# A change to a kernel

A Trainium2 kernel in raw Bass. Each change is traced through the code before it is run; then its result is given, and at the end why.

## The inputs

From the reference program:

~~~python
D_MODEL = 1024
BATCH = 1
SEQ = 256
DEPTH = 2
HEAD_DIM = 64
ROPE_THETA = 10000.0
NORM_EPS = 1e-6
Q_BLOCK = 128
NEG_INF = -1e30
NSA_Q_HEADS = 8
NSA_KV_HEADS = 2
NSA_GROUP = NSA_Q_HEADS // NSA_KV_HEADS
N_BRANCH = 3
CMP_LEN = 32
CMP_STRIDE = 16
CMP_HIDDEN = 256
SLC_LEN = 64
SLC_TOPN = 16
WIN_LEN = 512
FORCE_BONUS = 1e4
DIL_PAIRS = ((128, 1), (512, 4), (2048, 16))
DIL_N_GROUPS = len(DIL_PAIRS)
DIL_HEADS_PER_GROUP = 4
DIL_SLOT_HEADS = DIL_N_GROUPS * DIL_HEADS_PER_GROUP
DIL_MAX_WINDOW = max(w for w, _ in DIL_PAIRS)
SB_HEADS = D_MODEL // HEAD_DIM
D_FF = 2816
CONV_WIDTH = 3
NSA_Q_COLS = NSA_Q_HEADS * HEAD_DIM
NSA_KV_COLS = 2 * N_BRANCH * NSA_KV_HEADS * HEAD_DIM
NSA_GATE_COLS = NSA_Q_HEADS * N_BRANCH
DIL_COLS = 3 * DIL_SLOT_HEADS * HEAD_DIM
EVEN_IN = NSA_Q_COLS + NSA_KV_COLS + NSA_GATE_COLS + DIL_COLS
EVEN_OUT = NSA_Q_HEADS * HEAD_DIM + DIL_HEADS_PER_GROUP * HEAD_DIM
ODD_IN = 3 * SB_HEADS * HEAD_DIM
ODD_OUT = SB_HEADS * HEAD_DIM
def setup_inputs(seed: int = 0) -> dict:
    key = jax.random.key(seed)
    ks = jax.random.split(key, 13)
    n_even = (DEPTH + 1) // 2
    n_odd = DEPTH // 2
    f32 = jnp.float32
    def w(k, shape, fan_in):
        return jax.random.normal(k, shape, f32) * fan_in ** -0.5
    return {
        'x': jax.random.normal(ks[0], (BATCH, SEQ, D_MODEL), f32),
        'norm_g': 1.0 + 0.05 * jax.random.normal(ks[1], (DEPTH, 4, D_MODEL), f32),
        'even_w_in': w(ks[2], (n_even, D_MODEL, EVEN_IN), D_MODEL),
        'even_w_out': w(ks[3], (n_even, EVEN_OUT, D_MODEL), EVEN_OUT),
        'cmp_pe': 0.02 * jax.random.normal(ks[4], (n_even, 2, CMP_LEN, HEAD_DIM), f32),
        'cmp_w1': w(ks[5], (n_even, 2, CMP_LEN * HEAD_DIM, CMP_HIDDEN), CMP_LEN * HEAD_DIM),
        'cmp_w2': w(ks[6], (n_even, 2, CMP_HIDDEN, HEAD_DIM), CMP_HIDDEN),
        'odd_w_in': w(ks[7], (n_odd, D_MODEL, ODD_IN), D_MODEL),
        'odd_w_out': w(ks[8], (n_odd, ODD_OUT, D_MODEL), ODD_OUT),
        'ffn_w_up': w(ks[9], (DEPTH, D_MODEL, 2 * D_FF), D_MODEL),
        'ffn_conv_w': w(ks[10], (DEPTH, CONV_WIDTH, 2 * D_FF), CONV_WIDTH),
        'ffn_conv_b': 0.02 * jax.random.normal(ks[11], (DEPTH, 2 * D_FF), f32),
        'ffn_w_down': w(ks[12], (DEPTH, D_FF, D_MODEL), D_FF),
    }
def setup_inputs(seed=0):
    import zlib
    import numpy as np
    out = dict(_drawn_inputs(seed))
    spreads = {}
    factors = {}
    for name, (base, spread) in spreads.items():
        noise = np.random.default_rng([zlib.crc32(name.encode()), seed]).standard_normal(out[name].shape)
        drawn = base * np.exp(spread * noise) if base else spread * noise
        out[name] = jnp.asarray(drawn.astype(out[name].dtype))
    for name, factor in factors.items():
        out[name] = (out[name] * factor).astype(out[name].dtype)
    return out
~~~

## The kernel

This version passes the check below. Parts that the changes do not touch are left out, as marked.

~~~python
from contextlib import ExitStack
import numpy as np
import concourse.bass as bass
from concourse import mybir
F32 = mybir.dt.float32
F32R = mybir.dt.float32r
BF16 = mybir.dt.bfloat16
U32 = mybir.dt.uint32
ALU = mybir.AluOpType
ACT = mybir.ActivationFunctionType
AX = mybir.AxisListType
P = 128
SEQ = 256
TT = SEQ // P
D = 1024
KT = D // P
HD = 64
EPS = 1e-6
NEG = -1e30
NSA_HEADS = 8
NSA_G = 2
NSA_PER = NSA_HEADS // NSA_G
BRANCH = 3
CMP_LEN = 32
CMP_STRIDE = 16
NC = (SEQ - CMP_LEN) // CMP_STRIDE + 1
# ... lines 27 to 29 left out
CMP_H = 256
CKT = CMP_LEN * HD // P
DIL = (1, 4, 16)
DIL_WINDOW = (128, 512, 2048)
NG = len(DIL)
SLOTS = 4
# ... lines 36 to 39 left out
SCALE = HD ** -0.5
BLK = 512
UNIT = 4 * BLK
RING = 4
LOOK = 2
UP_CHUNKS = 2 * FT * P // BLK
EVEN_KT = (NSA_HEADS + SLOTS) * HD // P
STAGES = [("in0", 7 * 2 + 4), ("out0", 2 * EVEN_KT // 4), ("up0", UP_CHUNKS * 2), ("down0", 2 * FT // 4),
          ("in1", 6 * 2), ("out1", 2 * KT // 4), ("up1", UP_CHUNKS * 2), ("down1", 2 * FT // 4)]
FIRST_UNIT = {}
NUNITS = 0
for _name, _n in STAGES:
    FIRST_UNIT[_name] = NUNITS
    NUNITS += _n
# ... lines 54 to 60 stand in the diff
        def sem(name):
            return ctx.enter_context(nc.semaphore(name))
        def sb(name, shape, dt=F32, c=ctx):
            return c.enter_context(nc.sbuf_tensor(name, shape, dt))
        h = sb("h", [P, TT, D])
        xn = sb("xn", [P, TT, D])
        xpair = sb("xpair", [P, KT, 2, SEQ], F32R)
        xhi, xlo = xpair[:, :, 0, :], xpair[:, :, 1, :]
        raw = sb("raw", [P, RING, UNIT])
        whi = sb("whi", [P, RING, UNIT], F32R)
        wlo = sb("wlo", [P, RING, UNIT], F32R)
        c_gpre = sb("c_gpre", [P, D])
        c_gpost = sb("c_gpost", [P, D])
        c_conv = sb("c_conv", [P, 2 * UP_CHUNKS * 4 * 4])
        c_rope = sb("c_rope", [P, 2, 2, TT, HD])
        c_ropec = sb("c_ropec", [2 * NC, 2, HD])
        c_cmask = sb("c_cmask", [P, 2, TT, NC])
        c_mask = sb("c_mask", [P, NG + 1, SEQ], BF16)
        c_identf = sb("c_identf", [P, P])
        c_identb = sb("c_identb", [P, P], BF16)
        c_tri = sb("c_tri", [P, 2, P])
        wg_parts = sb("wg_parts", [P, KT, 2 * CPAD], F32R)
        tri_r = wg_parts[:].rearrange("p k n -> p (k n)")[:, 0:2 * P].rearrange("p (a c) -> p a c", a=2)
        c_w2 = sb("c_w2", [P, 2, 2, HD])
        c_pe2 = sb("c_pe2", [P, 2, CKT])
# ... lines 86 to 91 stand in the diff
        qkT = sb("qkT", [P, 18, SEQ], F32, a)
        gates = sb("gates", [P, TT, NSA_HEADS * BRANCH], F32, a)
# ... lines 94 to 129 left out
        act_g = sb("act_g", [P, 2, 2, SEQ], F32, a)
        hidf = sb("hidf", [P, 2, 2, SEQ], F32, a)
# ... lines 132 to 146 stand in the diff
        post_sq, post_ms, post_rstd, post_yg, post_h = (
            sem(s) for s in ("post_sq", "post_ms", "post_rstd", "post_yg", "post_h"))
        in_free_act = sem("in_free_act")
        rope_parts, staged, turned, turned_out = sem("rope_parts"), sem("staged"), sem("turned"), sem("turned_out")
        wg_pad, wg_done, gate_ready, gate_out, gate_turned, gate_tanh, gate_done = (
            sem(s) for s in ("wg_pad", "wg_done", "gate_ready", "gate_out", "gate_turned", "gate_tanh", "gate_done"))
        x2_turned, x2_out, xb_pad, xb_sum, xb_hid, xb_split = (
            sem(s) for s in ("x2_turned", "x2_out", "xb_pad", "xb_sum", "xb_hid", "xb_split"))
        hid_out, hid_turned, hid_gelu, hid_spread = (
            sem(s) for s in ("hid_out", "hid_turned", "hid_gelu", "hid_spread"))
        cmp_ready, kc_prod, kc_rot, vc_out, kc_turned, kc_out = (
            sem(s) for s in ("cmp_ready", "kc_prod", "kc_rot", "vc_out", "kc_turned", "kc_out"))
# ... lines 159 to 179 left out
        ITEMS = [("dil", 2 * pair + e, t) for pair in range(SLOTS // 2) for t in reversed(range(TT)) for e in range(2)] + \
# ... lines 181 to 204 left out
        EVEN_END, ODD_END = ends(EVEN_STEPS, FIRST_UNIT["in0"]), ends(ODD_STEPS, FIRST_UNIT["in1"])
# ... lines 206 to 208 left out
        T_BANK = (4, 4, 4, 0)
        UP_BANK = (2, 6)
        def y_bank(p, t, c):
# ... lines 212 to 218 stand in the diff
            return slice(c * BLK, (c + 1) * BLK)
        def maps_of(n):
            return NG if ITEMS[n][0] == "dil" else 4
        def exps_until(n):
            return sum(1 if kind == "dil" else 4 for kind, _, _ in ITEMS[:n + 1])
        def coefs_until(n):
            return sum(1 if kind == "dil" else 2 for kind, _, _ in ITEMS[:n + 1])
        block = ctx.enter_context(nc.Block())
# ... lines 227 to 236 stand in the diff
                                     (tables_in, c_pe2[:], pe2), (late_in, c_w2[:], cmpw2),
                                     (late_in, c_ropec[:], ropec), (late_in, c_cmask[:], cmask),
                                     (late_in, c_rows[:], rows), (late_in, c_tri[:], tri), (late_in, c_conv[:], convw)):
                sp.dma_start(dst, src).then_inc(signal, 16)
            rounds = (NUNITS - RING) // RING
            with sp.Fori(0, rounds) as i:
                for s in range(RING):
                    sp.wait_ge(lo_done, RING * i + (s + 1))
                    sp.dma_start(raw[:, s, :], weights[bass.ds(RING * i + (RING + s), 1)]
                                 .rearrange("u p n -> (u p) n")).then_inc(raw_in[s], 16)
            for u in range(RING + rounds * RING, NUNITS):
                sp.wait_ge(lo_done, u - RING + 1)
                sp.dma_start(raw[:, u % RING, :], weights[u]).then_inc(raw_in[u % RING], 16)
            for t in range(TT):
                for c in range(2):
                    sp.wait_ge(post_h, 2 * (3 * TT + t) + c + 1)
                    sp.dma_start(out[t * P:(t + 1) * P, colhalf(c)], h[:, t, colhalf(c)]).then_inc(out_done, 16)
            sp.wait_ge(out_done, 16 * 2 * TT)
        @block.scalar
        def _(act):
# ... lines 257 to 264 stand in the diff
                if wait_used:
                    act.wait_ge(unit_used, at[0] - (RING - 1))
# ... lines 267 to 275 stand in the diff
            def split_ahead(u):
# ... lines 277 to 288 stand in the diff
                squares(p, 0)
                post_squares(p - 1, 1)
                pre_his(p, 0)
                squares(p, 1)
                pre_his(p, 1)
                if p < 3:
# ... lines 295 to 301 stand in the diff
                    act.wait_ge(pre_tr, 2 * (p * TT + t) + c + 1)
                    act.copy(xhi[:, 4 * c:4 * c + 4, t * P:(t + 1) * P],
                             ps[:, T_BANK[p] + 2 * t + c, :].rearrange("p (k c) -> p k c", c=P)).then_inc(pre_hi, 1)
            def post_squares(p, part):
                order = Y_ORDER[p]
                cut = 2 if p == 0 else 3
                for c, t in order[:cut] if part == 0 else order[cut:]:
                    act.wait_ge(y_done[t], 2 * p + c + 1)
                    act.activation(xn[:, t, colhalf(c)], ps[:, y_bank(p, t, c), :], ACT.Square,
                                   scale=D ** -0.5, accum_out=meanh[:, 1, t, c:c + 1]).then_inc(post_sq, 1)
# ... lines 312 to 327 stand in the diff
                act.wait_ge(it_max, n + 1)
                if n >= 3:
                    act.wait_ge(it_turned, n - 2)
                if kind == "dil":
                    act.activation(probs[:, s, 0:NG * w].rearrange("p (m c) -> p m c", c=w),
                                   psh[:, o:o + NG, 0:w], ACT.Exp, bias=stat[:, v, 0:1],
                                   accum_out=stat[:, v, 4:5]).then_inc(it_exp, 1)
                else:
                    for m in range(4):
                        act.activation(probs[:, s, m * w:(m + 1) * w], psh[:, o + m, 0:w], ACT.Exp,
                                       bias=stat[:, v, m:m + 1], accum_out=stat[:, v, 4 + m:5 + m]).then_inc(it_exp, 1)
# ... lines 339 to 344 left out
            def tile_hi(tile):
                act.wait_ge(it_pv, TILE_DONE[tile])
                act.copy(xhi[:, tile, :], ps[:, 6 + tile % 2, 0:SEQ]).then_inc(ot_hi, 1)
            u = FIRST_UNIT["in0"]
            for step in EVEN_STEPS:
# ... lines 350 to 356 left out
                if step == ("unit", 0, 0):
                    act.wait_ge(wg_in, 16)
                    act.wait_ge(wg_pad, 1)
# ... lines 360 to 377 stand in the diff
                        v = psh[par * HD:(par + 1) * HD, 12:16, :].rearrange("p k (m two) -> p k m two", two=2)
                        act.copy(x2[par * HD:(par + 1) * HD, :, :], v[:, :, :, par]).then_inc(x2_out, 1)
                elif step == ("unit", 1, 1):
                    act.wait_ge(xb_sum, 4)
                    act.wait_ge(xb_pad, 1)
                    act.copy(xb_parts[:, :, :, 0:2 * NC], xbf[:].rearrange("p a (k n) -> p a k n", k=CKT)).then_inc(xb_hid, 1)
                elif step[0] == "turn":
# ... lines 385 to 387 left out
                    act.copy(qkT[:, 4 * (c - 1):4 * (c - 1) + n, :], psh[:, 8:8 + n, :]).then_inc(turned_out, 1)
                elif step == ("cmp1", 1, 1):
                    act.wait_ge(unit_used, EVEN_END["cmp1", 1])
                    act.copy(hid[:], ps[0:2 * CPAD, 6:8, 0:CMP_H]).then_inc(hid_out, 1)
                elif step == ("hidT",):
                    act.wait_ge(hid_turned, 1)
                    act.activation(hidT[:], ps[:, 6, 0:4 * 2 * NC].rearrange("p (k n) -> p k n", k=4),
                                   ACT.Gelu_apprx_tanh).then_inc(hid_gelu, 1)
# ... lines 396 to 402 stand in the diff
                    it_probs(0)
                    it_probs(1)
# ... lines 405 to 411 stand in the diff
                    tile_hi(TILE_OUT[n])
                if n + 2 < NI:
# ... lines 414 to 421 left out
            def ffn(layer):
                pre(2 * layer + 1)
                act.wait_ge(late_in, 16 * LATE)
                act.preload_act_table_set("gelu_apprx_tanh_and_others")
                u0, k0 = FIRST_UNIT[f"up{layer}"], layer * UP_CHUNKS
                def identities(par, at, cofs):
                    b0 = up_bank(layer, par)
# ... lines 429 to 434 left out
                    for bank in range(2):
                        if not first:
                            act.wait_ge(up_sum, 2 * (at - 1) + (2 * layer * (UP_CHUNKS - 1) + bank + 1))
                        for m in (2 * bank, 2 * bank + 1):
                            act.activation(conv[:, par, m, :], ps[:, b0 + m, 0:SEQ], ACT.Identity,
                                           scale=c_conv[:, bass.ds(cofs + (4 * m + 2), 1)],
# ... lines 441 to 522 left out
        def _(dve):
            def split(slot, at):
                dve.wait_ge(hi_done, at + 1)
                dve.tensor_tensor(wlo[:, slot, :], raw[:, slot, :], whi[:, slot, :].bitcast(F32),
# ... lines 527 to 533 stand in the diff
                    dve.wait_ge(hi_done, u + 1)
                    dve.wait_ge(first_lo, before + 1)
                dve.tensor_tensor(wlo[:, slot, uhalf(i)], raw[:, slot, uhalf(i)], whi[:, slot, uhalf(i)].bitcast(F32),
                                  ALU.subtract).then_inc(lo_done if i else first_lo, 1)
            def split_ahead(u):
                v = u + LOOK
                if v < NUNITS:
                    split(v % RING, v)
            def pre_ms_of(p, t):
                dve.wait_ge(pre_sq, 2 * (p * TT + t + 1))
# ... lines 544 to 550 stand in the diff
                                             c_gpre[:, colhalf(c)], ALU.mult, ALU.mult).then_inc(pre_xn, 1)
# ... lines 552 to 558 stand in the diff
            def post_gain(p, c, t):
                dve.wait_ge(post_sq, 4 * p + Y_ORDER[p].index((c, t)) + 1)
                dve.tensor_tensor(xn[:, t, colhalf(c)], ps[:, y_bank(p, t, c), :], c_gpost[:, colhalf(c)],
                                  ALU.mult).then_inc(post_yg, 1)
            def post_ms_of(p, t):
                dve.wait_ge(post_sq, 4 * p + Y_ORDER[p].index((1, t)) + 1)
                dve.tensor_scalar(ms[:, 1, t:t + 1], meanh[:, 1, t, 0:1], meanh[:, 1, t, 1:2], EPS, ALU.add,
# ... lines 566 to 572 left out
            def junction(p):
# ... lines 574 to 588 left out
                if p < 3:
                    pre_los(p + 1, 0)
# ... lines 591 to 606 stand in the diff
                if c >= 2:
                    dve.wait_ge(staged, TT * (c - 1))
                parts = {1: [(0, 8, 0)], 2: [(0, 8, 0)], 3: [(0, 4, 0), (4, 8, 1)], 4: [(0, 8, 1)], 5: [(0, 4, 1)]}[c]
                for t in range(TT):
                    src = ps[:, bank + t, :].rearrange("p (h d) -> p h d", d=HD)
# ... lines 612 to 625 left out
            for step in EVEN_STEPS:
# ... lines 627 to 632 left out
                if step == ("unit", 0, 0):
                    dve.wait_ge(wg_done, 1)
                    dve.tensor_tensor(wg_parts[:, :, CPAD:CPAD + NSA_HEADS * BRANCH], c_wg[:],
                                      wg_parts[:, :, 0:NSA_HEADS * BRANCH].bitcast(F32), ALU.subtract).then_inc(wg_done, 1)
                elif step[0] == "unit" and step[2] == 1 and 2 <= step[1] <= 5:
                    rotate(step[1])
# ... lines 639 to 644 stand in the diff
                    dve.tensor_tensor(xb_parts[:, :, :, CPAD:CPAD + 2 * NC], xbf[:].rearrange("p a (k n) -> p a k n", k=CKT),
                                      xb_parts[:, :, :, 0:2 * NC].bitcast(F32), ALU.subtract).then_inc(xb_split, 1)
                elif step == ("gateT",):
                    dve.wait_ge(gate_tanh, 1)
                    dve.tensor_scalar(gates[:], gates[:], 0.5, 0.5, ALU.mult, ALU.add).then_inc(gate_done, 1)
                elif step == ("x2T",):
# ... lines 651 to 660 left out
                elif step == ("hidT",):
                    dve.wait_ge(hid_gelu, 1)
                    dve.wait_ge(vc_zero, 1)
                    for k in range(2):
                        src = hidT[:, 2 + k, :].rearrange("p (g n) -> p g n", g=2)
# ... lines 666 to 669 left out
                elif step == ("cmp2",):
# ... lines 671 to 673 left out
                    src = ps[0:2 * NC, 7, 0:HD]
# ... lines 675 to 847 left out
            def sb_softplus(n, hd):
                sp = sb_sp[:, n % 3, hd]
# ... lines 850 to 859 left out
            for step in ODD_STEPS:
                if step[0] == "unit":
# ... lines 862 to 870 left out
                    if step[1] in ODD_TILE and step[2] == 1:
                        c = step[1]
                        dve.wait_ge(unit_used, ODD_END["unit", c])
                        b0 = 4 * (c % 2)
                        dve.tensor_scalar(qkT[:, ODD_TILE[c]:ODD_TILE[c] + 4, :], psh[:, b0:b0 + 4, :],
                                          SCALE if c % 2 else 1.0, None, ALU.mult).then_inc(turned_out, 1)
# ... lines 877 to 886 left out
            plain_stage("out1")
            junction(2)
# ... lines 889 to 896 stand in the diff
                ins = pool.memset(wg_parts[:, :, o + NSA_HEADS * BRANCH:o + CPAD].bitcast(F32), 0.0)
            ins.then_inc(wg_pad, 1)
            def power(p, which, t, ready, done):
                pool.wait_ge(ready, TT * p + t + 1)
# ... lines 901 to 908 stand in the diff
                ins = pool.memset(xb_parts[:, :, :, o:o + 2].bitcast(F32), 0.0)
            ins.then_inc(xb_pad, 1)
# ... lines 911 to 947 left out
            def sb_split(n, hd):
# ... lines 949 to 953 left out
                pool.tensor_tensor(sb_splo[:, n % 2, hd], sb_sp[:, n % 3, hd], sb_sphi[:, n % 2, hd].bitcast(F32),
                                   ALU.subtract).then_inc(sb_spl, 1)
# ... lines 956 to 959 left out
            ffn(1)
        @block.tensor
# ... lines 962 to 968 stand in the diff
            def three(out, s_hi, s_lo, m_hi, m_lo, start, stop, shared=False):
                pe.matmul(out, s_hi, m_hi, start=start, stop=False, skip_group_check=shared)
                pe.matmul(out, s_hi, m_lo, start=False, stop=False, skip_group_check=shared)
                return pe.matmul(out, s_lo, m_hi, start=False, stop=stop, skip_group_check=shared)
            def tile_block(slot, b, kt, ohi, olo, t, out, start, stop):
                cols, tok = slice(b * BLK, (b + 1) * BLK), slice(t * P, (t + 1) * P)
                return three(out, ohi[:, kt, tok], olo[:, kt, tok], whi[:, slot, cols], wlo[:, slot, cols], start, stop)
# ... lines 976 to 986 left out
            def channel_blocks(slot, par, half):
                for m in range(4):
                    for b in range(4):
                        kt = 4 * half + b
                        cols = slice(b * BLK + m * P, b * BLK + (m + 1) * P)
                        ins = three(psh[:, 4 * par + m, :], whi[:, slot, cols], wlo[:, slot, cols],
                                    xhi[:, kt, :], xlo[:, kt, :], kt == 0 and m % 2 == 0, kt == KT - 1, True)
                ins.then_inc(unit_used, 1)
            def channel_unit(u, par, half):
                pe.wait_ge(lo_done, u + 1)
                channel_blocks(u % RING, par, half)
            def first_units(u0, p, bank=0, tile_ready=None):
                def products(x, w, u, blocks, t):
                    for b in blocks:
                        kt = 4 * (u - u0) + b
                        ins = pe.matmul(ps[:, bank + t, :], x[:, kt, t * P:(t + 1) * P],
                                        w[:, u % RING, b * BLK:(b + 1) * BLK], start=kt == 0 and x is xhi and w is whi,
# ... lines 1004 to 1029 stand in the diff
                    ins = low(u0 + 1, t)
                    if t == TT - 1:
# ... lines 1032 to 1037 stand in the diff
                    c, kt, u, b = blk // kts, blk % kts, u0 + blk // 4, blk % 4
                    if b == 0 or blk == first:
                        pe.wait_ge(lo_done, u + 1)
                    if ready is not None and c == 0:
                        ready(kt, tiles)
                    for t in tiles:
                        ins = tile_block(u % RING, b, kt, ohi, olo, t, ps[:, y_bank(p, t, c), :], kt == 0, kt == kts - 1)
                        if kt == kts - 1:
                            ins.then_inc(y_done[t], 1)
                    if b == 3 and tiles[-1] == TT - 1:
                        if kt == kts - 1:
                            pe.wait_ge(y_done[TT - 1], 2 * p + c + 1)
                            pe.sem_inc(unit_used, 1)
                        else:
                            ins.then_inc(unit_used, 1)
            def out_proj(name, p, kts, ohi, olo, first, ready=None):
                tail = 2 * kts - 8
# ... lines 1055 to 1062 stand in the diff
                if n >= 2:
                    pe.wait_ge(it_exp, exps_until(n - 1))
                for g in range(NG):
                    for e in range(2):
                        hd = g * SLOTS + ITEMS[n + e][1]
                        rows = slice(HD * e, HD * e + HD)
# ... lines 1069 to 1077 left out
            def nsa_qk(n):
                _, j, t = ITEMS[n]
                o, w = s_half(n), P * (t + 1)
                tok = slice(t * P, (t + 1) * P)
# ... lines 1082 to 1084 left out
                for g in range(NSA_G):
                    rows = slice(g * HD, (g + 1) * HD)
# ... lines 1087 to 1126 left out
            def dil_values(n):
                t = ITEMS[n][2]
                o = tile_out(n, n + 1)
                for m in range(NG):
                    for kt in range(t + 1):
                        k = m * (t + 1) + kt
                        for e in range(2):
                            v0 = V_DIL + (m * SLOTS + ITEMS[n + e][1]) * HD
# ... lines 1135 to 1138 left out
            def nsa_values(n):
                _, j, t = ITEMS[n]
# ... lines 1141 to 1143 left out
                for br in range(2):
                    for kt in range(t + 1):
                        for g in range(NSA_G):
                            k, v0 = (2 * g + br) * (t + 1) + kt, (V_SLC, V_WIN)[br] + g * HD
# ... lines 1148 to 1152 left out
            for step in EVEN_STEPS:
# ... lines 1154 to 1156 left out
                if step[0] == "unit":
                    c, half = step[1:]
                    if c >= 2 and half == 0:
                        if c == 2:
                            pe.wait_ge(in_free_act, 1)
# ... lines 1162 to 1167 left out
                            pe.wait_ge(cs_step, 1)
                            in_unit(u, 6, half)
# ... lines 1170 to 1176 stand in the diff
                    for kt in range(KT):
                        for part in (xhi, xlo):
                            ins = pe.matmul(ps[0:2 * CPAD, 7, 0:SEQ], wg_parts[:, kt, :], part[:, kt, :],
                                            start=kt == 0 and part is xhi, stop=kt == KT - 1 and part is xlo)
                    ins.then_inc(gate_ready, 1)
                elif step == ("gateT",):
                    pe.wait_ge(gate_out, 1)
                    pe.wait_ge(late_in, 16 * LATE)
# ... lines 1185 to 1189 left out
                elif step == ("x2T",):
                    pe.wait_ge(in_free_act, 1)
                    pe.wait_ge(gate_out, 1)
                    for kg in range(4):
                        for t in range(TT):
                            src = xn[:, 0, t * BLK + kg * P:t * BLK + (kg + 1) * P]
# ... lines 1196 to 1209 left out
                elif step[0] == "cmp1":
# ... lines 1211 to 1215 left out
                    for b in range(8):
                        kt = 8 * half + b
                        cols = slice(b * CMP_H, (b + 1) * CMP_H)
# ... lines 1219 to 1410 left out
def lay_out(x, norm_g, even_w_in, even_w_out, cmp_pe, cmp_w1, cmp_w2, odd_w_in, odd_w_out, ffn_w_up, ffn_conv_w,
# ... lines 1412 to 1432 left out
    c1 = cmp_w1[0].reshape(2, 2, 8, P, CMP_H).transpose(0, 1, 3, 2, 4).reshape(4, P, UNIT)
# ... lines 1434 to 1439 left out
    weights = np.concatenate([in0[:5], c1[:1], in0[5:6], c1[1:2], in0[6:7], c1[2:3], in0[7:8], c1[3:], in0[8:], blocks_out(w_out0), up(0),
# ... lines 1441 to 1443 left out
    wgate = w[:, gate0:dil0].reshape(KT, P, NSA_HEADS * BRANCH).transpose(1, 0, 2)
    cmpw2 = cmp_w2[0].reshape(2, 2, P, HD).transpose(2, 0, 1, 3)
    pe2 = cmp_pe[0].reshape(2, CKT, 2, HD).transpose(2, 3, 0, 1).reshape(P, 2, CKT)
    gpre = norm_g[:, 0::2].reshape(4, D)
    gpost = norm_g[:, 1::2].reshape(4, D)
    taps = np.concatenate([ffn_conv_w, ffn_conv_b[:, None]], axis=1)
    convw = taps.reshape(2, 4, 2, UP_CHUNKS, 2, P).transpose(5, 0, 3, 2, 4, 1).reshape(P, -1)
# ... lines 1451 to 1456 left out
    rope = np.stack([tab * f32(SCALE), tab], axis=1)
    ends = np.arange(NC) * CMP_STRIDE + CMP_LEN - 1
    ropec = np.tile(rotary(ends), (1, 2, 1)).transpose(1, 0, 2)
    seen = ends[None, :] <= np.arange(SEQ)[:, None]
    cmask = np.stack([np.where(seen, 0.0, NEG), seen]).reshape(2, TT, P, NC).transpose(2, 0, 1, 3)
    t, k = P + np.arange(P)[:, None], np.arange(SEQ)[None, :]
    ok = [(k <= t) & (t - k <= win) & ((t - k) % dil == 0) for win, dil in zip(DIL_WINDOW, DIL)]
    ok.append(np.arange(P)[:, None] < np.arange(SEQ)[None, :])
    masks = np.where(np.stack(ok, 1), 0.0, NEG)
    tri = -np.stack([np.arange(P)[:, None] >= np.arange(P)[None, :], np.ones((P, P))], 1)
    row = np.arange(P)[:, None]
    pairsum = (row % CPAD == np.arange(2 * NC)[None, :]) & (row < 2 * CPAD)
# ... lines 1469 to 1476 stand in the diff
    from concourse.bass_utils import run_bass_kernel_spmd
    arrays = lay_out(**{n: np.asarray(v) for n, v in inputs.items()})
    nc = bacc.Bacc("TRN2", target_bir_lowering=False, num_devices=1)
    args = {n: nc.dram_tensor(f"in_{n}", v.shape, mybir.dt.from_np(v.dtype), kind="ExternalInput").ap()
            for n, v in arrays.items()}
    out = nc.dram_tensor("out_0", (SEQ, D), F32, kind="ExternalOutput").ap()
    build(nc, out=out, **args)
    r = run_bass_kernel_spmd(nc, [{f"in_{n}": v for n, v in arrays.items()}], core_ids=[0])
    return r.results[0]["out_0"].reshape(1, SEQ, D)
~~~

## The check

Each version is built for the chip and then run in the instruction-level simulator with its race detector on. The run must end, and the outputs must be finite and agree with the reference within bounds. A version can fail by a data race, a semaphore race, a deadlock, NaN or inf, wrong values, a read of memory that it has not written, or a refusal by the build. The simulator fills memory that was never written with NaN and refuses most reads of bytes that still belong to an earlier tile. The race detector takes semaphore waits and drains, with what follows from them, as order. Queue order serves between TensorE's matmuls and transposes, except in the row-tile case below; on another engine it does not order a compute instruction's write after an earlier compute instruction's read, whatever the distance. It also counts as data races, when nothing orders them, two engines on one PSUM bank and 32-partition quadrant, reads included; two matmuls from different row tiles of one tiling mode into one bank and quadrant; and two Pool instructions in which different Q7 cores both read or both write the same 16 partitions, the cores being counted from each operand's start partition. A wait on an engine's compute instruction covers its earlier compute instructions. Most reads of SBUF or PSUM bytes last written under another tensor's name are refused, padding included.

## Change 1, to the kernel above

~~~diff
--- before.py
+++ after.py
@@ -54,7 +54,7 @@
 TQ, TDQ, TDK, TSLC, TWIN = 0, 4, 10, 16, 17
 V_KC, V_VC, V_SLC, V_WIN, V_DIL = 0, 128, 256, 384, 512
 TABLES, LATE = 3, 6
-def build(nc, x, weights, wgate, cmpw2, pe2, gpre, gpost, convw, rope, ropec, cmask, rows, masks, identf, tri,
+def build(nc, x, weights, wgate, cmpw2, pe2, gpre, gpost, convw, rope, ropec, cmask, rows, masks, gcol, tri,
           out):
     ctx = ExitStack()
     with ctx:
@@ -86,6 +86,8 @@
         meanh = sb("meanh", [P, 2, TT, 2])
         ms = sb("ms", [P, 2, TT])
         rstd = sb("rstd", [P, 2, TT])
+        rstdh = sb("rstdh", [P, TT])
+        c_gcol = sb("c_gcol", [P, KT])
         mhalf = sb("mhalf", [P, 1])
         a = ctx.enter_context(ExitStack())
         vbuf = sb("vbuf", [P, TT, 1280], F32, a)
@@ -132,15 +134,30 @@
         ps = ctx.enter_context(nc.psum_tensor("ps", [P, 8, BLK], F32))
         psq = ps[:, :, :].rearrange("p b (q c) -> p (b q) c", c=P)
         psh = ps[:, :, :].rearrange("p b (q c) -> p (b q) c", c=SEQ)
-        ident_in, gpre_in, gpost_in, wg_in, tables_in, late_in = (
-            sem(s + "_in") for s in ("ident", "gpre", "gpost", "wg", "tables", "late"))
+        HALVED = 2
+        PIECES = [(0, 0, 1), (0, 1, 2), (0, 2, 4), (1, 0, 2), (1, 2, 4)]
+        SPLIT_ONCE = sum(1 for _, _, b1 in PIECES if b1 < 4)
+        def piece_of(i):
+            u, b0, b1 = PIECES[i]
+            return u, slice(b0 * BLK, b1 * BLK), b1 == 4
+        def pieces_until(i):
+            return sum(1 for _, _, b1 in PIECES[:i + 1] if b1 < 4)
+        def normed_until(p, t):
+            return 2 * ((p - 1) * TT + t)
+        ROW_K, ROW_T0, ROW_T1 = 4, 5, 6
+        ROW_BANK = (4, 2, 3, 6)
+        gcol_in, gpre_in, gpost_in, wg_in, tables_in, late_in = (
+            sem(s + "_in") for s in ("gcol", "gpre", "gpost", "wg", "tables", "late"))
         x_in = [sem(f"x_in{t}") for t in range(TT)]
         out_done = sem("out_done")
         raw_in = [sem(f"raw_in{s}") for s in range(RING)]
-        first_in = [sem(f"first_in{i}") for i in range(4)]
+        first_in = [sem(f"first_in{i}") for i in range(len(PIECES))]
         first_hi, first_lo = sem("first_hi"), sem("first_lo")
         hi_done, lo_done, unit_used = sem("hi_done"), sem("lo_done"), sem("unit_used")
         half_set, mask_cast = sem("half_set"), sem("mask_cast")
+        warm_set, ident_zero, ident_set = sem("warm_set"), sem("ident_zero"), sem("ident_set")
+        row_gain, row_hi, row_lo, half_rstd, rope_set = (
+            sem(s) for s in ("row_gain", "row_hi", "row_lo", "half_rstd", "rope_set"))
         pre_sq, pre_ms, pre_rstd, pre_xn, pre_tr, pre_hi, pre_lo = (
             sem("pre_" + s) for s in ("sq", "ms", "rstd", "xn", "tr", "hi", "lo"))
         y_done = [sem(f"y_done{t}") for t in range(TT)]
@@ -212,7 +229,6 @@
             return 2 * (1 - t) + c if p == 0 else (0, 2, 4)[p - 1] + 2 * t + c
         def up_bank(layer, par):
             return 4 * ((par + 1 - layer) % 2)
-        HALVED = 2
         def uhalf(i):
             return slice(i * UNIT // 2, (i + 1) * UNIT // 2)
         def colhalf(c):
@@ -227,10 +243,11 @@
         @block.sync
         def _(sp):
             sp.dma_start(h[:, 0, :], x[0:P, :]).then_inc(x_in[0], 16)
-            for u in range(HALVED):
-                for i in range(2):
-                    sp.dma_start(raw[:, u, uhalf(i)], weights[u, :, uhalf(i)]).then_inc(first_in[2 * u + i], 16)
-            sp.dma_start(h[:, 1, :], x[P:2 * P, :]).then_inc(x_in[1], 16)
+            for i in range(len(PIECES)):
+                u, cols, done = piece_of(i)
+                sp.dma_start(raw[:, u, cols], weights[u, :, cols]).then_inc(first_in[i], 16)
+                if u == 0 and done:
+                    sp.dma_start(h[:, 1, :], x[P:2 * P, :]).then_inc(x_in[1], 16)
             for u in range(HALVED, RING):
                 sp.dma_start(raw[:, u, :], weights[u]).then_inc(raw_in[u], 16)
             for signal, dst, src in ((wg_in, c_wg[:], wgate), (tables_in, mask_f, masks), (tables_in, c_rope[:], rope),
@@ -257,8 +274,7 @@
             def load_gain(dst, src, p, signal):
                 act.dma_start(dst[:], src[p:p + 1, :].partition_broadcast(P)
                               .rearrange("p a n -> p (a n)")).then_inc(signal, 16)
-            load_gain(c_gpre, gpre, 0, gpre_in)
-            act.dma_start(c_identf[:], identf).then_inc(ident_in, 16)
+            act.dma_start(c_gcol[:], gcol).then_inc(gcol_in, 16)
             act.preload_act_table_set("gelu_apprx_tanh_and_others")
             def split(slot, at, wait_used):
                 act.wait_ge(raw_in[slot], 16 * (at[1] - (1 if slot < HALVED else 0)))
@@ -267,9 +283,7 @@
                 act.copy(whi[:, slot, :], raw[:, slot, :]).then_inc(hi_done, 1)
             def split_half(u, i):
                 slot = u % RING
-                if u < HALVED:
-                    act.wait_ge(first_in[2 * u + i], 16)
-                elif i == 0:
+                if i == 0:
                     act.wait_ge(raw_in[slot], 16 * (u // RING + 1 - (1 if slot < HALVED else 0)))
                     act.wait_ge(unit_used, u - (RING - 1))
                 act.copy(whi[:, slot, uhalf(i)], raw[:, slot, uhalf(i)]).then_inc(hi_done if i else first_hi, 1)
@@ -277,12 +291,27 @@
                 v = u + LOOK
                 if v < NUNITS:
                     split(v % RING, (v, v // RING + 1), v >= RING)
+            def split_piece(i):
+                u, cols, done = piece_of(i)
+                act.wait_ge(first_in[i], 16)
+                act.copy(whi[:, u, cols], raw[:, u, cols]).then_inc(hi_done if done else first_hi, 1)
+            def row_squares(t, c):
+                act.wait_ge(x_in[t], 16)
+                act.activation(vbuf[:, t, colhalf(c)], h[:, t, colhalf(c)], ACT.Square, scale=D ** -0.5,
+                               accum_out=meanh[:, 0, t, c:c + 1]).then_inc(pre_sq, 1)
+            def row_block_hi(k):
+                if k == 0:
+                    act.wait_ge(gcol_in, 16)
+                    act.wait_ge(pre_tr, 1)
+                act.activation(xhi[:, k, 0:P], ps[:, ROW_BANK[k], 0:P], ACT.Identity,
+                               scale=c_gcol[:, k:k + 1]).then_inc(row_hi, 1)
+            def row_half_hi(t, c):
+                act.wait_ge(row_gain, 2 * t + c)
+                act.copy(xhi[:, 4 * c:4 * c + 4, t * P:(t + 1) * P],
+                         xn[:, t, colhalf(c)].rearrange("p (k c) -> p k c", c=P)).then_inc(row_hi, 1)
             def squares(p, t):
                 for c in range(2):
-                    if p == 0:
-                        act.wait_ge(x_in[t], 16)
-                    else:
-                        act.wait_ge(post_h, 2 * ((p - 1) * TT + t) + c + 1)
+                    act.wait_ge(post_h, 2 * ((p - 1) * TT + t) + c + 1)
                     act.activation(xn[:, t, colhalf(c)], h[:, t, colhalf(c)], ACT.Square, scale=D ** -0.5,
                                    accum_out=meanh[:, 0, t, c:c + 1]).then_inc(pre_sq, 1)
             def pre(p):
@@ -295,7 +324,7 @@
                     next_gpre(p)
                 load_gain(c_gpost, gpost, p, gpost_in)
             def next_gpre(p):
-                act.wait_ge(pre_xn, 2 * TT * (p + 1))
+                act.wait_ge(pre_xn, normed_until(p + 1, 0))
                 load_gain(c_gpre, gpre, p + 1, gpre_in)
             def pre_his(p, t):
                 for c in range(2):
@@ -312,16 +341,29 @@
             def plain_stage(name, ahead=0):
                 for u in range(FIRST_UNIT[name] + ahead, FIRST_UNIT[name] + dict(STAGES)[name]):
                     split_ahead(u)
-            squares(0, 0)
-            split_half(0, 0)
-            pre_his(0, 0)
-            split_half(0, 1)
-            split_half(1, 0)
-            split_half(1, 1)
-            squares(0, 1)
-            pre_his(0, 1)
-            next_gpre(0)
+            row_block_hi(0)
+            row_block_hi(1)
+            split_piece(0)
+            split_piece(1)
+            row_block_hi(2)
+            row_block_hi(3)
+            split_piece(2)
+            row_half_hi(0, 1)
+            row_squares(0, 0)
+            split_piece(3)
+            row_half_hi(1, 0)
+            split_piece(4)
+            row_half_hi(1, 1)
+            row_squares(0, 1)
+            row_squares(1, 0)
+            row_squares(1, 1)
+            load_gain(c_gpre, gpre, 1, gpre_in)
             load_gain(c_gpost, gpost, 0, gpost_in)
+            def values_out(v0, bank, c0, c1):
+                for t in range(TT):
+                    ins = act.activation(vbuf[:, t, v0:v0 + c1 - c0], ps[:, bank + t, c0:c1], ACT.Identity,
+                                         scale=rstd[:, 0, t:t + 1])
+                ins.then_inc(in_free_act, 1)
             def it_probs(n):
                 kind, _, t = ITEMS[n]
                 s, w, o, v = n % 3, P * (t + 1), s_half(n), n % 4
@@ -360,18 +402,22 @@
                     act.copy(wg_parts[:, :, 0:NSA_HEADS * BRANCH], c_wg[:]).then_inc(wg_done, 1)
                 elif step == ("unit", 0, 1):
                     act.wait_ge(unit_used, EVEN_END["unit", 0])
+                    act.wait_ge(pre_rstd, TT)
                     for t in range(TT):
                         src = ps[:, t, 0:4 * HD].rearrange("p (k d) -> p k d", d=HD).unsqueeze(2)
-                        act.copy(xn[:, 0, t * BLK:(t + 1) * BLK].rearrange("p (k e d) -> p k e d", e=2, d=HD),
-                                 src.to_broadcast([P, 4, 2, HD]))
-                    act.copy(vbuf[:, :, V_SLC:BLK], ps[:, 0:2, V_SLC:BLK]).then_inc(in_free_act, 1)
+                        act.activation(xn[:, 0, t * BLK:(t + 1) * BLK].rearrange("p (k e d) -> p k e d", e=2, d=HD),
+                                       src.to_broadcast([P, 4, 2, HD]), ACT.Identity, scale=rstd[:, 0, t:t + 1])
+                    values_out(V_SLC, 0, V_SLC, BLK)
                 elif step == ("gate",):
                     act.wait_ge(gate_ready, 1)
                     act.copy(gatesT, ps[0:2 * CPAD, 7, 0:SEQ]).then_inc(gate_out, 1)
                 elif step == ("gateT",):
                     act.wait_ge(gate_turned, 1)
-                    act.activation(gates[:], ps[:, 4, 0:TT * NSA_HEADS * BRANCH].rearrange("p (t c) -> p t c", t=TT),
-                                   ACT.Tanh, scale=0.5).then_inc(gate_tanh, 1)
+                    act.wait_ge(half_rstd, 1)
+                    n = NSA_HEADS * BRANCH
+                    for t in range(TT):
+                        ins = act.activation(gates[:, t, :], ps[:, 4, t * n:(t + 1) * n], ACT.Tanh, scale=rstdh[:, t:t + 1])
+                    ins.then_inc(gate_tanh, 1)
                 elif step == ("x2T",):
                     act.wait_ge(x2_turned, 1)
                     for par in range(2):
@@ -396,7 +442,7 @@
                 elif step == ("unit", 5, 1):
                     act.wait_ge(unit_used, EVEN_END["unit", 5])
                     act.wait_ge(rope_parts, TT * 5)
-                    act.copy(vbuf[:, :, 512:768], ps[:, 2:4, 256:512]).then_inc(in_free_act, 1)
+                    values_out(V_DIL, 2, 256, BLK)
                 elif step == ("unit", 6, 1):
                     act.wait_ge(cs_step, 4)
                     act.activation(pcm[:, :, 0:NC], pcm[:, :, 0:NC], ACT.Exp).then_inc(cs_exp, 1)
@@ -405,7 +451,7 @@
             for n in range(NI + 2):
                 if n == 2:
                     act.wait_ge(unit_used, EVEN_END["unit", 6])
-                    act.copy(vbuf[:, :, 768:1280], ps[:, 6:8, :]).then_inc(in_free_act, 1)
+                    values_out(V_DIL + 256, 6, 0, BLK)
                 if n < NI:
                     it_turned_out(n)
                 if n in TILE_OUT:
@@ -527,7 +573,7 @@
                                   ALU.subtract).then_inc(lo_done, 1)
             def split_half(u, i):
                 slot = u % RING
-                before = u if u < HALVED else HALVED + u - (FIRST_UNIT["out0"] + LOOK)
+                before = SPLIT_ONCE + u - (FIRST_UNIT["out0"] + LOOK)
                 if i == 0:
                     dve.wait_ge(first_hi, before + 1)
                 else:
@@ -544,7 +590,7 @@
                 dve.tensor_scalar(ms[:, 0, t:t + 1], meanh[:, 0, t, 0:1], meanh[:, 0, t, 1:2], EPS, ALU.add,
                                   ALU.add).then_inc(pre_ms, 1)
             def pre_normed(p, t):
-                dve.wait_ge(gpre_in, 16 * (p + 1))
+                dve.wait_ge(gpre_in, 16 * p)
                 dve.wait_ge(pre_rstd, p * TT + t + 1)
                 for c in range(2):
                     dve.scalar_tensor_tensor(xn[:, t, colhalf(c)], h[:, t, colhalf(c)], rstd[:, 0, t:t + 1],
@@ -552,7 +598,7 @@
             def pre_los(p, t):
                 tok = slice(t * P, (t + 1) * P)
                 for c in range(2):
-                    dve.wait_ge(pre_hi, 2 * (p * TT + t) + c + 1)
+                    dve.wait_ge(pre_hi, normed_until(p, t) + c + 1)
                     dve.tensor_tensor(xlo[:, 4 * c:4 * c + 4, tok],
                                       ps[:, T_BANK[p] + 2 * t + c, :].rearrange("p (k c) -> p k c", c=P),
                                       xhi[:, 4 * c:4 * c + 4, tok].bitcast(F32), ALU.subtract).then_inc(pre_lo, 1)
@@ -591,16 +637,50 @@
                     pre_ms_of(p + 1, 1)
                     pre_normed(p + 1, 1)
                     pre_los(p + 1, 1)
+            def split_piece(i):
+                u, cols, done = piece_of(i)
+                if done:
+                    dve.wait_ge(hi_done, u + 1)
+                else:
+                    dve.wait_ge(first_hi, pieces_until(i))
+                dve.tensor_tensor(wlo[:, u, cols], raw[:, u, cols], whi[:, u, cols].bitcast(F32),
+                                  ALU.subtract).then_inc(lo_done if done else first_lo, 1)
+            def row_block_lo(k):
+                if k == 0:
+                    dve.wait_ge(gcol_in, 16)
+                    dve.wait_ge(pre_tr, 1)
+                dve.wait_ge(row_hi, k + 1)
+                dve.scalar_tensor_tensor(xlo[:, k, 0:P], ps[:, ROW_BANK[k], 0:P], c_gcol[:, k:k + 1],
+                                         xhi[:, k, 0:P].bitcast(F32), ALU.mult, ALU.subtract).then_inc(row_lo, 1)
+            def row_half_gain(t, c):
+                dve.wait_ge(pre_tr, 2 * t + c + 1)
+                dve.tensor_tensor(xn[:, t, colhalf(c)].rearrange("p (k c) -> p k c", c=P),
+                                  ps[:, T_BANK[0] + 2 * t + c, :].rearrange("p (k c) -> p k c", c=P),
+                                  c_gcol[:, 4 * c:4 * c + 4].unsqueeze(2).to_broadcast([P, 4, P]),
+                                  ALU.mult).then_inc(row_gain, 1)
+            def row_half_lo(t, c):
+                dve.wait_ge(row_gain, 2 * t + c)
+                dve.wait_ge(row_hi, ROW_K + 2 * t + c)
+                tok = slice(t * P, (t + 1) * P)
+                dve.tensor_tensor(xlo[:, 4 * c:4 * c + 4, tok], xn[:, t, colhalf(c)].rearrange("p (k c) -> p k c", c=P),
+                                  xhi[:, 4 * c:4 * c + 4, tok].bitcast(F32), ALU.subtract).then_inc(row_lo, 1)
+            row_block_lo(0)
+            row_block_lo(1)
+            split_piece(0)
+            split_piece(1)
+            row_block_lo(2)
+            row_block_lo(3)
+            row_half_gain(0, 1)
+            split_piece(2)
+            row_half_lo(0, 1)
+            row_half_gain(1, 0)
+            split_piece(3)
+            row_half_gain(1, 1)
+            row_half_lo(1, 0)
+            split_piece(4)
+            row_half_lo(1, 1)
             pre_ms_of(0, 0)
-            pre_normed(0, 0)
-            split_half(0, 0)
-            pre_los(0, 0)
-            split_half(0, 1)
-            split_half(1, 0)
-            split_half(1, 1)
             pre_ms_of(0, 1)
-            pre_normed(0, 1)
-            pre_los(0, 1)
             def rotate(c):
                 bank = 2 * (c % 2)
                 dve.wait_ge(unit_used, EVEN_END["unit", c])
@@ -639,6 +719,7 @@
                 elif step == ("unit", 2, 0):
                     dve.wait_ge(tables_in, 16 * TABLES)
                     dve.wait_ge(mask_cast, 1)
+                    dve.wait_ge(rope_set, TT)
                     rotate(1)
                 elif step == ("unit", 1, 1):
                     dve.wait_ge(xb_hid, 1)
@@ -889,8 +970,13 @@
             ffn(1)
         @block.gpsimd
         def _(pool):
+            pool.memset(c_mask[:, 0:2, :], 0.0).then_inc(warm_set, 1)
             pool.memset(mhalf[:], -0.5).then_inc(half_set, 1)
+            pool.memset(c_identf[:], 0.0).then_inc(ident_zero, 1)
             pool.wait_ge(half_set, 1)
+            pool.wait_ge(ident_zero, 1)
+            pool.affine_select(c_identf[:], c_identf[:], [[-1, P]], ALU.not_equal, 1.0, base=0,
+                               channel_multiplier=1).then_inc(ident_set, 1)
             pool.sem_inc(up_free, 1)
             pool.sem_inc(up_hf, 1)
             for o in (0, CPAD):
@@ -901,8 +987,14 @@
                 pool.tensor_tensor(rstd[:, which, t:t + 1], ms[:, which, t:t + 1], mhalf[:], ALU.pow).then_inc(done, 1)
             for t in range(TT):
                 power(0, 0, t, pre_ms, pre_rstd)
-            pool.wait_ge(ident_in, 16)
+            pool.wait_ge(pre_rstd, TT)
+            pool.tensor_scalar(rstdh[:], rstd[:, 0, :], 0.5, None, ALU.mult).then_inc(half_rstd, 1)
             pool.wait_ge(tables_in, 16 * TABLES)
+            for t in range(TT):
+                pool.tensor_scalar(c_rope[:, :, :, t, :], c_rope[:, :, :, t, :], rstd[:, 0, t:t + 1], None,
+                                   ALU.mult).then_inc(rope_set, 1)
+            pool.wait_ge(ident_set, 1)
+            pool.wait_ge(pre_tr, TT + 1)
             pool.tensor_copy(c_mask[:], mask_f)
             pool.tensor_copy(c_identb[:], c_identf[:]).then_inc(mask_cast, 1)
             for o in (2 * NC, CPAD + 2 * NC):
@@ -962,7 +1054,7 @@
         def _(pe):
             def pre(p, t):
                 for c in range(2):
-                    pe.wait_ge(pre_xn, 2 * (p * TT + t) + c + 1)
+                    pe.wait_ge(pre_xn, normed_until(p, t) + c + 1)
                     for k in range(4 * c, 4 * c + 4):
                         ins = pe.transpose(psq[:, 4 * T_BANK[p] + 8 * t + k, :], xn[:, t, k * P:(k + 1) * P], c_identf[:])
                     ins.then_inc(pre_tr, 1)
@@ -1004,26 +1096,16 @@
                                         stop=kt == KT - 1 and x is xlo)
                     return ins
                 def high(u, blocks, t):
-                    pe.wait_ge(pre_hi, 2 * (p * TT + t) + u - u0 + 1)
+                    pe.wait_ge(pre_hi, normed_until(p, t) + u - u0 + 1)
                     return products(xhi, whi, u, blocks, t)
                 def low(u, t):
-                    pe.wait_ge(pre_lo, 2 * (p * TT + t) + u - u0 + 1)
+                    pe.wait_ge(pre_lo, normed_until(p, t) + u - u0 + 1)
                     return products(xlo, whi, u, range(4), t)
                 for t in range(TT):
                     for u in (u0, u0 + 1):
-                        if p == 0 and t == 0:
-                            pe.wait_ge(first_hi, u + 1)
-                            high(u, (0, 1), t)
-                            pe.wait_ge(first_lo, u + 1)
-                            products(xhi, wlo, u, (0, 1), t)
-                            pe.wait_ge(hi_done, u + 1)
-                            high(u, (2, 3), t)
-                            pe.wait_ge(lo_done, u + 1)
-                            products(xhi, wlo, u, (2, 3), t)
-                        else:
-                            pe.wait_ge(lo_done, u + 1)
-                            high(u, range(4), t)
-                            products(xhi, wlo, u, range(4), t)
+                        pe.wait_ge(lo_done, u + 1)
+                        high(u, range(4), t)
+                        products(xhi, wlo, u, range(4), t)
                     low(u0, t)
                     if t == 0:
                         pre(p, 1)
@@ -1032,6 +1114,63 @@
                         ins.then_inc(unit_used, 2)
                     elif tile_ready is not None:
                         ins.then_inc(tile_ready, 1)
+            def rows_turned(t):
+                pe.wait_ge(x_in[t], 16)
+                for c in range(2):
+                    for k in range(4 * c, 4 * c + 4):
+                        at = 4 * ROW_BANK[k] if 4 * t + c == 0 else 4 * T_BANK[0] + 8 * t + k
+                        ins = pe.transpose(psq[:, at, :], h[:, t, k * P:(k + 1) * P], c_identf[:])
+                    ins.then_inc(pre_tr, 1)
+            def keep_warm(count):
+                zeros = c_mask[:, 0:2, :].rearrange("p m c -> p (m c)")
+                for _ in range(count):
+                    pe.matmul(ps[:, 7, 0:3 * P], zeros[:, 0:P], zeros[:, 0:3 * P], start=True, stop=True)
+            def row_units():
+                def products(x, w, kts, t, start=False, stop=False):
+                    for kt in kts:
+                        u, b = kt // 4, kt % 4
+                        ins = pe.matmul(ps[:, t, :], x[:, kt, t * P:(t + 1) * P], w[:, u, b * BLK:(b + 1) * BLK],
+                                        start=start and kt == kts[0], stop=stop and kt == kts[-1])
+                    return ins
+                def kts_of(i):
+                    u, b0, b1 = PIECES[i]
+                    return range(4 * u + b0, 4 * u + b1)
+                def high(i):
+                    kts = kts_of(i)
+                    if piece_of(i)[2]:
+                        pe.wait_ge(hi_done, PIECES[i][0] + 1)
+                    else:
+                        pe.wait_ge(first_hi, pieces_until(i))
+                    pe.wait_ge(row_hi, min(kts[-1] + 1, ROW_T0))
+                    products(xhi, whi, kts, 0, i == 0)
+                    pe.wait_ge(row_lo, min(kts[-1] + 1, ROW_T0))
+                    products(xlo, whi, kts, 0)
+                def low(i):
+                    if piece_of(i)[2]:
+                        pe.wait_ge(lo_done, PIECES[i][0] + 1)
+                    else:
+                        pe.wait_ge(first_lo, pieces_until(i))
+                    products(xhi, wlo, kts_of(i), 0, stop=i == len(PIECES) - 1)
+                for i in range(2):
+                    high(i)
+                    low(i)
+                high(2)
+                rows_turned(1)
+                low(2)
+                high(3)
+                pe.wait_ge(row_hi, ROW_T1)
+                products(xhi, whi, range(0, 4), 1, True)
+                products(xhi, wlo, range(0, 4), 1)
+                low(3)
+                pe.wait_ge(row_lo, ROW_T1)
+                products(xlo, whi, range(0, 4), 1)
+                high(4)
+                low(4)
+                pe.wait_ge(row_hi, ROW_T1 + 1)
+                products(xhi, whi, range(4, 8), 1)
+                products(xhi, wlo, range(4, 8), 1)
+                pe.wait_ge(row_lo, ROW_T1 + 1)
+                products(xlo, whi, range(4, 8), 1, stop=True).then_inc(unit_used, 2)
             def out_blocks(name, p, kts, ohi, olo, first, last, ready=None, tiles=range(TT)):
                 u0 = FIRST_UNIT[name]
                 for blk in range(first, last):
@@ -1055,8 +1194,11 @@
                 out_blocks(name, p, kts, ohi, olo, first, tail, ready)
                 for t in range(TT):
                     out_blocks(name, p, kts, ohi, olo, max(first, tail), 2 * kts, ready, (t,))
-            pe.wait_ge(ident_in, 16)
-            pre(0, 0)
+            pe.wait_ge(warm_set, 1)
+            keep_warm(8)
+            pe.wait_ge(ident_set, 1)
+            rows_turned(0)
+            keep_warm(5)
             def dil_qk(n):
                 t = ITEMS[n][2]
                 w, tok = P * (t + 1), slice(t * P, (t + 1) * P)
@@ -1170,7 +1312,7 @@
                     elif c > 0:
                         in_unit(u, 2 * (c % 2), half)
                     elif half == 1:
-                        first_units(u - 1, 0)
+                        row_units()
                     u += 1
                 elif step == ("gate",):
                     pe.wait_ge(wg_done, 2)
@@ -1469,8 +1611,7 @@
     rows = np.concatenate([row // NCP == np.arange(CM)[None, :], pairsum], axis=1)
     arrays = dict(x=x.reshape(SEQ, D), weights=weights, wgate=wgate, cmpw2=cmpw2, pe2=pe2, gpre=gpre, gpost=gpost,
                   convw=convw, rope=rope.astype(f32), ropec=ropec.astype(f32), cmask=cmask.astype(f32), rows=rows.astype(f32),
-                  masks=masks.astype(f32), identf=np.eye(P, dtype=f32),
-                  tri=tri.astype(f32))
+                  masks=masks.astype(f32), gcol=gpre[0].reshape(KT, P).T, tri=tri.astype(f32))
     return {n: np.ascontiguousarray(v) for n, v in arrays.items()}
 def kernel(**inputs):
     import concourse.bacc as bacc
~~~

### Trace

1. Hunks in order.
- `identf` becomes `gcol`; new tensors `rstdh`, `c_gcol`.
- `PIECES`, `normed_until`, `ROW_*`, `ROW_BANK = (4, 2, 3, 6)`; new semaphores; five `first_in`.
- SP: units 0 and 1 load in five pieces.
- ACT: `c_gcol` load; `split_piece`, `row_squares` (into `vbuf`), `row_block_hi`, `row_half_hi`; `next_gpre` count; new opening; `values_out`, `xn` and `gates` scaled by `rstd`/`rstdh`.
- DVE: `before`, `gpre_in`, `pre_hi` counts; `split_piece`, `row_block_lo`, `row_half_gain`, `row_half_lo`; `rope_set` wait.
- Pool: `c_mask[:, 0:2]` zeroed, identity by `affine_select`, `rstdh`, `c_rope` scaled, `pre_tr` wait.
- PE: `pre_*` counts, `rows_turned`, `keep_warm` (bank 7), `row_units`.
- Host: `gcol`.

2. Pieces. `SPLIT_ONCE` = 3 (i = 0, 1, 3); `pieces_until` gives 1, 2, 2, 3, 3. ACT raises `first_hi` at pieces 0, 1, 3 and `hi_done` at 2, 4; DVE mirrors with `first_lo` and `lo_done`. At `u = FIRST_UNIT["out0"] + LOOK`, `before` = 3 and the wait is for `first_hi` 4, the first increment after the pieces. `raw_in` keeps its `slot < HALVED` offset. The counts agree.

3. Shifted counts. Stage 0 no longer raises `pre_xn`, `pre_hi`, `pre_lo`. `normed_until(1, 0)` = 0, so p = 1 waits for 1 and 2. `next_gpre(1)` waits for `normed_until(2, 0)` = 4, all of p = 1. `gpre_in`: first load is row 1, `16 * p` = 16. `pre_tr` still takes 4 increments in stage 0, `pre_sq` 4, so `pre_his` and `pre_ms_of` hold. `row_hi`: blocks 1 to 4, half (0,1) 5, (1,0) 6, (1,1) 7; `row_half_lo` waits `4 + 2t + c` = 5, 6, 7. `row_gain` gives 1, 2, 3 for `2t + c`.

4. Banks of `rows_turned(0)`. c = 0 writes banks 4, 2, 3, 6; c = 1 uses `at` = 16 + k = 20 to 23, bank 5. ACT reads 4, 2, 3, 6 after `pre_tr` 1 while PE writes 5, 7 and later 0: disjoint. DVE's `row_block_lo(k)` waits `row_hi >= k + 1`, so it reads bank `ROW_BANK[k]` after ACT finished there, while ACT is on another bank. The Trainium skill, PSUM — Partial Sum Buffer, counts read against read as a collision; that wait closes it.

5. Does `rows_turned(1)` overwrite bank 6 under `row_block_lo(3)`? It writes `at` = 24 to 31, banks 6 and 7. It follows `high(2)`, kts 2 and 3, which waits `row_hi >= 4` and `row_lo >= 4`. Both readers of bank 6 are done. Bank 7 earlier held only `keep_warm` matmuls, TensorE in queue order, full 128-row operands.

6. Deadlock in the opening? PE `high(2)` needs `hi_done` 1 (ACT piece 2, after block 3) and `row_lo` 4 (DVE, before any `pre_tr` 3 wait). Then `pre_tr` reaches 3, 4. ACT `row_half_hi(0, 1)` needs `row_gain` 1, which needs `pre_tr` 2. DVE `row_half_gain(1, 0)` needs `pre_tr` 3, available. `low(2)` needs DVE piece 2, earlier in its queue. `high(3)`: `first_hi` 3, `row_hi` and `row_lo` min(6, 5) = 5. `row_hi` 6 needs `row_gain` 2. DVE piece 4 needs `hi_done` 2, after ACT `row_half_hi(1, 0)`. `row_lo` 7 needs `row_hi` 7, needs `row_gain` 3. No cycle appears.

7. Accumulation. Tile 0, bank 0: `start` at kt 0 of `high(0)`, `stop` at kt 7 of `low(4)`; each kt gets hi·hi, lo·hi, hi·lo. Tile 1 is in bank 1 with its own `start`, so the interleaved groups share no bank. `high(3)` and `high(4)` read `xhi`/`xlo` kt 4 to 7, tokens 0:128, written by half (0,1), covered by count 5.

8. Does `pool.wait_ge(pre_tr, TT + 1)` protect the zeros? `keep_warm(5)` comes before `rows_turned(1)`; increment 3 sits on a later PE instruction and covers it. The Pool memset of `c_mask` precedes `half_set`, which Pool waits on. The overwrite by `tensor_copy(c_mask[:], mask_f)` is ordered.

9. `xn` on ACT. `row_half_hi(1, 0)` reads `xn[:, 1]`, `(0, 1)` reads `xn[:, 0, 512:1024]`; step ("unit", 0, 1) writes `xn[:, 0]` after `unit_used` of unit 0, raised by the last matmul after `row_hi` 7 and `row_lo` 7. Reads by ACT and DVE are covered.

10. `vbuf` scratch. `row_squares` writes `vbuf[:, t, 0:1024]`; `values_out` rewrites it. Chain: `pre_sq` 4, `pre_ms` 2, `pre_rstd` 2, and `act.wait_ge(pre_rstd, TT)` orders both this and the `rstd` reads. The lines deciding whether `mask_f`, `c_wg` or `gatesT` alias `vbuf` or `xn` are left out. The same holds for the memset behind `vc_zero`; Pool passes `pre_rstd` 2 before its left-out part.

11. Pool neighbours. The Trainium skill, GPSIMD Engine Reference, warns that consecutive Pool instructions are no barrier between cores. Every new operand starts at partition 0 with 128 partitions, so each core keeps its own 16. `affine_select` waits on `ident_zero`; `rstdh` waits on `pre_rstd`; the `c_identb` copy waits on `ident_set`. `c_rope` scaling follows `tables_in`, and t = 0, 1 are disjoint. The operand `c_rope[:, :, :, t, :]` has free dims 2, 2, 64. DVE's first `rotate(1)` waits on `rope_set` 2. No Pool operand is in PSUM.

12. When is `rstd[:, 0]` rewritten? `power(1, 0, ...)` comes after the output projection, which depends on the last `values_out` through `in_free_act` and attention; Pool's own reads are covered by `rope_set` and `half_rstd` waits upstream of that chain.

13. Values. After the transpose, partition is channel, `gcol[p, k] = g[128k + p]`. The `affine_select` value p − j keeps 0 where nonzero and fills 1.0 on the diagonal, if the fill applies where the test fails. `rstd` is applied per token after the projection: kc/vc copies, slc/win values, gates (0.5·rstd), rotary tables, dil values; all with tokens on partitions. Chunk 0 columns 256:512 are values, rotated keys come through `rotate`; the column order is left out. `xlo` = ps·g − xhi uses one PSUM tensor input, legal; `row_half_gain` likewise.

14. Removed waits. `ident_in` is replaced by `ident_set`. `row_half_gain` reads `c_gcol` after `gcol_in` in `row_block_lo(0)`. Banks 2, 3 are reused by unit 1 after `row_lo` 7; banks 4 to 7 likewise. `row_half_gain(1, 1)` reads bank 7 before `row_lo` 7, and the gate matmul follows `row_units`. The new SBUF tensors hold 40 bytes a partition; the total cannot be formed.

15. Weighing. No printed line yields a fault. The riskiest new access is `rows_turned(1)` into bank 6, closed by `pe.wait_ge(row_lo, min(kts[-1] + 1, ROW_T0))` at 4; next the zeros in `c_mask`, closed by the `pre_tr` 3 wait. Remaining risk is aliasing of `vbuf` in unprinted lines and the builder's view of float32r outputs and `affine_select`. The forecast is a pass.

Verdict before the run: it passes the check (chance of passing: 66 in 100).

### Result

The version passed the check. It also gave the right result on a Trainium2 chip.

## Why change 1 passed

A near version failed with a data race:

~~~text
PsumBankConflict: PSUM bank conflict (core 0): DVE READ(ps) and the earlier Activation READ(ps) both use PSUM bank 4, partitions 0-31, and nothing orders them: the earlier instruction is Activation instruction #7 and engine DVE is only synchronized with Activation instructions through #2.
Prior Instruction I-146 : ACT Activation out=[dt.float32r@xpair_set+1536:[[4096, 128], [1, 128]]] in=[dt.float32@ps_set+2432:[[4096, 128], [1, 128]], 0, dt.float32@c_gcol_set+3:[[8, 128], [1, 1]], 0] func=ActivationFunctionType.Identity  update:S[row_hi]++1
[cut]
~~~

From that version to this one:

~~~diff
--- before.py
+++ after.py
@@ -146,4 +146,5 @@
             return 2 * ((p - 1) * TT + t)
         ROW_K, ROW_T0, ROW_T1 = 4, 5, 6
+        ROW_BANK = (4, 2, 3, 6)
         gcol_in, gpre_in, gpost_in, wg_in, tables_in, late_in = (
             sem(s + "_in") for s in ("gcol", "gpre", "gpost", "wg", "tables", "late"))
@@ -303,5 +304,5 @@
                     act.wait_ge(gcol_in, 16)
                     act.wait_ge(pre_tr, 1)
-                act.activation(xhi[:, k, 0:P], psq[:, 4 * T_BANK[0] + k, :], ACT.Identity,
+                act.activation(xhi[:, k, 0:P], ps[:, ROW_BANK[k], 0:P], ACT.Identity,
                                scale=c_gcol[:, k:k + 1]).then_inc(row_hi, 1)
             def row_half_hi(t, c):
@@ -650,5 +651,5 @@
                     dve.wait_ge(pre_tr, 1)
                 dve.wait_ge(row_hi, k + 1)
-                dve.scalar_tensor_tensor(xlo[:, k, 0:P], psq[:, 4 * T_BANK[0] + k, :], c_gcol[:, k:k + 1],
+                dve.scalar_tensor_tensor(xlo[:, k, 0:P], ps[:, ROW_BANK[k], 0:P], c_gcol[:, k:k + 1],
                                          xhi[:, k, 0:P].bitcast(F32), ALU.mult, ALU.subtract).then_inc(row_lo, 1)
             def row_half_gain(t, c):
@@ -1118,5 +1119,6 @@
                 for c in range(2):
                     for k in range(4 * c, 4 * c + 4):
-                        ins = pe.transpose(psq[:, 4 * T_BANK[0] + 8 * t + k, :], h[:, t, k * P:(k + 1) * P], c_identf[:])
+                        at = 4 * ROW_BANK[k] if 4 * t + c == 0 else 4 * T_BANK[0] + 8 * t + k
+                        ins = pe.transpose(psq[:, at, :], h[:, t, k * P:(k + 1) * P], c_identf[:])
                     ins.then_inc(pre_tr, 1)
             def keep_warm(count):
~~~

The weakest place is the new opening, where ScalarE (`row_block_hi`) and VectorE (`row_block_lo`) both read the first four transposed blocks from PSUM. The Trainium skill, PSUM — Partial Sum Buffer, states the rule: two engines on one bank and quadrant at once collide, reads against reads and disjoint columns included. The message applies the same rule.

In the near version all four blocks sat at `psq[:, 4 * T_BANK[0] + k, :]`, slots 16 to 19, all in bank 4. `dve.wait_ge(row_hi, k + 1)` orders the DVE read after ACT's blocks 0 to k, not after later blocks. The prior instruction is block 3: `c_gcol_set+3`, `ps_set+2432` = 4·512 + 3·128, `xpair_set+1536` = 3·512. The message does not print the DVE instruction; its counts point to `row_block_lo(0)`, which waits for `row_hi` 1 alone: block 3 is #7, and #2 lies five places before it, where `row_block_hi(0)` stands in ACT's opening. By that page, such a collision on the chip raises an error and can return wrong data (not run).

`ROW_BANK = (4, 2, 3, 6)` gives each block its own bank, so the `row_hi` wait covers the one ACT read of that bank. The move puts block 3 in bank 6, which `rows_turned(1)` rewrites (`at` 24 to 27). `high(2)` comes first and waits for `row_hi` and `row_lo` at min(4, 5) = 4, which covers both readers.

The trace in hindsight. The forecast was right. Step 4 decided it: it set the banks 4, 2, 3, 6 against `dve.wait_ge(row_hi, k + 1)` and named the read-against-read rule, the fault of the near version. Step 5 closed the reuse of bank 6. Steps 10, 12 and 13 rested on left-out lines (aliasing of `vbuf`, the attention chain before `rstd` is rewritten, the column order); step 13 guessed the fill side of `affine_select`, and step 14 formed no SBUF total. The pass settles these: the build accepted the space and operands, the race detector found nothing, and the values agreed, on the chip too.

To carry over. When a change lets ScalarE and VectorE read the same transposed blocks out of PSUM in a staggered order, work out the bank of every block and check that each wait covers all of the other engine's accesses to that bank, not only the same columns. After blocks move to other banks, check the next TensorE write into each of those banks against both readers.
